# Start-up transposes reordered with one evacuation moved from the vector to the scalar engine, and a tail of extra float32r matmuls after the last down projection

A Trainium2 kernel in raw Bass, reviewed for correctness before it was run.

## The reference

~~~python
import jax, jax.numpy as jnp
from jax import lax
import numpy as np
D_MODEL = 2048
BATCH = 1
SEQ = 256
DEPTH = 1
N_META = 16
D_MIX = D_MODEL
D_SC = D_MIX // 2
D_CF = D_MIX - D_SC
SC_WIDTH = 3
CF_WIDTH = 31
D_IN = 3 * D_SC + 2 * D_CF
D_FF = 5632
FFN_RES_SCALE = 0.5
EPS = 1e-6
kernel_name = "hymba_parallel_shortconv_conformer_macaron"
def rmsnorm(x, g):
    xf = x.astype(jnp.float32)
    y = xf * lax.rsqrt(jnp.mean(xf * xf, axis=-1, keepdims=True) + EPS)
    return (y * g.astype(jnp.float32)).astype(x.dtype)
def layernorm(x, g, b):
    xf = x.astype(jnp.float32)
    mu = jnp.mean(xf, axis=-1, keepdims=True)
    var = jnp.mean(jnp.square(xf - mu), axis=-1, keepdims=True)
    y = (xf - mu) * lax.rsqrt(var + EPS)
    return (y * g.astype(jnp.float32) + b.astype(jnp.float32)).astype(x.dtype)
def causal_dwconv(x, w):
    k, c = w.shape
    return lax.conv_general_dilated(
        x, w.astype(x.dtype)[:, None, :], window_strides=(1,), padding=[(k - 1, 0)],
        dimension_numbers=("NWC", "WIO", "NWC"), feature_group_count=c)
def swiglu(h, w_gate, w_up, w_down):
    return (jax.nn.silu(h @ w_gate) * (h @ w_up)) @ w_down
def setup_inputs(seed: int = 0) -> dict:
    key = jax.random.key(seed)
    ks = jax.random.split(key, 24)
    f32 = jnp.float32
    nrm = lambda k, shape, scale: (jax.random.normal(k, shape, f32) * scale).astype(f32)
    gain = lambda k, shape: 1.0 + 0.05 * jax.random.normal(k, shape, f32)
    L = DEPTH
    return {
        "x": jax.random.normal(ks[0], (BATCH, SEQ, D_MODEL), f32),
        "meta_tokens": nrm(ks[1], (N_META, D_MODEL), 1.0),
        "ffn1_norm": gain(ks[2], (L, D_MODEL)),
        "ffn1_w_gate": nrm(ks[3], (L, D_MODEL, D_FF), D_MODEL ** -0.5),
        "ffn1_w_up": nrm(ks[4], (L, D_MODEL, D_FF), D_MODEL ** -0.5),
        "ffn1_w_down": nrm(ks[5], (L, D_FF, D_MODEL), D_FF ** -0.5),
        "mix_norm": gain(ks[6], (L, D_MODEL)),
        "w_in": nrm(ks[7], (L, D_MODEL, D_IN), D_MODEL ** -0.5),
        "b_in": nrm(ks[8], (L, D_IN), 0.02),
        "conv_sc_w": nrm(ks[9], (L, SC_WIDTH, D_SC), SC_WIDTH ** -0.5),
        "conv_cf_w": nrm(ks[10], (L, CF_WIDTH, D_CF), CF_WIDTH ** -0.5),
        "conv_cf_b": nrm(ks[11], (L, D_CF), 0.02),
        "ln_cf_g": gain(ks[12], (L, D_CF)),
        "ln_cf_b": nrm(ks[13], (L, D_CF), 0.02),
        "w_out": nrm(ks[14], (L, D_MIX, D_MODEL), D_MIX ** -0.5),
        "ffn2_norm": gain(ks[15], (L, D_MODEL)),
        "ffn2_w_gate": nrm(ks[16], (L, D_MODEL, D_FF), D_MODEL ** -0.5),
        "ffn2_w_up": nrm(ks[17], (L, D_MODEL, D_FF), D_MODEL ** -0.5),
        "ffn2_w_down": nrm(ks[18], (L, D_FF, D_MODEL), D_FF ** -0.5),
        "final_norm": gain(ks[19], (D_MODEL,)),
    }
def token_mixing(h, w_in, b_in, conv_sc_w, conv_cf_w, conv_cf_b, ln_cf_g, ln_cf_b, w_out):
    u = h @ w_in + b_in.astype(h.dtype)
    b_sc = u[..., :D_SC]
    c_sc = u[..., D_SC:2 * D_SC]
    v_sc = u[..., 2 * D_SC:3 * D_SC]
    a_cf = u[..., 3 * D_SC:3 * D_SC + D_CF]
    g_cf = u[..., 3 * D_SC + D_CF:]
    y_sc = b_sc * causal_dwconv(c_sc * v_sc, conv_sc_w)
    z = a_cf * jax.nn.sigmoid(g_cf)
    z = causal_dwconv(z, conv_cf_w) + conv_cf_b.astype(z.dtype)
    y_cf = jax.nn.silu(layernorm(z, ln_cf_g, ln_cf_b))
    return jnp.concatenate([y_sc, y_cf], axis=-1) @ w_out
def reference(x, meta_tokens, ffn1_norm, ffn1_w_gate, ffn1_w_up, ffn1_w_down, mix_norm, w_in, b_in,
              conv_sc_w, conv_cf_w, conv_cf_b, ln_cf_g, ln_cf_b, w_out,
              ffn2_norm, ffn2_w_gate, ffn2_w_up, ffn2_w_down, final_norm):
    bsz = x.shape[0]
    meta = jnp.broadcast_to(meta_tokens.astype(x.dtype)[None], (bsz, N_META, x.shape[-1]))
    hs = jnp.concatenate([meta, x], axis=1)
    for l in range(DEPTH):
        hs = hs + FFN_RES_SCALE * swiglu(rmsnorm(hs, ffn1_norm[l]), ffn1_w_gate[l], ffn1_w_up[l], ffn1_w_down[l])
        hs = hs + token_mixing(rmsnorm(hs, mix_norm[l]), w_in[l], b_in[l], conv_sc_w[l], conv_cf_w[l],
                               conv_cf_b[l], ln_cf_g[l], ln_cf_b[l], w_out[l])
        hs = hs + FFN_RES_SCALE * swiglu(rmsnorm(hs, ffn2_norm[l]), ffn2_w_gate[l], ffn2_w_up[l], ffn2_w_down[l])
    out = rmsnorm(hs, final_norm)
    return out[:, N_META:]
_drawn_inputs = setup_inputs
def setup_inputs(seed=0):
    import zlib
    import numpy as np
    out = dict(_drawn_inputs(seed))
    spreads = {}
    factors = {'b_in': 2.828, 'conv_cf_b': 4.561, 'ln_cf_g': 2.959, 'ln_cf_b': 8.0, 'ffn2_norm': 3.503}
    for name, (base, spread) in spreads.items():
        noise = np.random.default_rng([zlib.crc32(name.encode()), seed]).standard_normal(out[name].shape)
        drawn = base * np.exp(spread * noise) if base else spread * noise
        out[name] = __import__('jax').numpy.asarray(drawn.astype(out[name].dtype))
    for name, factor in factors.items():
        out[name] = (out[name] * factor).astype(out[name].dtype)
    return out
~~~

## The kernel before

This version passed the check below.

Parts that the change does not touch are left out, as marked.

~~~python
from contextlib import ExitStack
import concourse.bass as bass
from concourse import mybir
ALU = mybir.AluOpType
ACT = mybir.ActivationFunctionType
F32 = mybir.dt.float32
F32R = mybir.dt.float32r
P = 128
EPS = 1e-6
BLOCK = 1024
RING = 4
BANK = 512
SET = 4
def build(nc, x, meta_tokens, ffn1_norm, ffn1_w_gate, ffn1_w_up, ffn1_w_down, mix_norm, w_in, b_in,
          conv_sc_w, conv_cf_w, conv_cf_b, ln_cf_g, ln_cf_b, w_out,
          ffn2_norm, ffn2_w_gate, ffn2_w_up, ffn2_w_down, final_norm, out):
    D = x.shape[2]
    SEQ = x.shape[1]
    META = meta_tokens.shape[0]
    T = META + SEQ
    FF = ffn1_w_gate.shape[2]
    KD = D // P
    KF = FF // P
    DS = conv_sc_w.shape[2]
    KS = DS // P
    SCW = conv_sc_w.shape[1]
    CFW = conv_cf_w.shape[1]
    PAD = CFW - 1 - META
    HALVES = SEQ // P
    ALL = slice(0, T)
    KEPT = slice(META, T)
    G_FF = KF // 2
    G_D = KD // SET
    G_MIX = KS // 2
    G_B = KS // SET
    N_GU = 2 * KD // 4
    N_DOWN = KF // 2
    N_B = KD // 2
    N_OUT = KS // 2
# ... lines 40 to 50 left out
    with ExitStack() as ctx:
        def sb(name, shape, dt=F32):
            return ctx.enter_context(nc.sbuf_tensor(name, shape, dt))
        def sem(name):
            return ctx.enter_context(nc.semaphore(name))
        ps = ctx.enter_context(nc.psum_tensor("ps", [P, 2 * SET, BANK], F32))
        ROW_BLOCK, BUFFER = T, 4 * T
# ... lines 58 to 81 left out
        x_sums, meta_sum = tok[:, 0:3, :].rearrange("p s h -> p h s"), tok[:, 3, 0:1]
        def at(name, offset, shape, dt=F32):
            return nc.alloc_sbuf_tensor_at(name, shape, dt, offset=offset)
        sum_hi = at("sum_hi", sq_at, [P, T], F32R)
        sum_lo = at("sum_lo", sq_at + 4 * T, [P, T], F32R)
        x_hi = at("x_hi", x_at, [P, KD, T], F32R)
        x_lo = at("x_lo", x_at + 4 * KD * T, [P, KD, T], F32R)
        x2_hi = at("x2_hi", x_at + 0, [P, KD, SEQ], F32R)
        x2_lo = at("x2_lo", x_at + 0 + 4 * KD * SEQ, [P, KD, SEQ], F32R)
        def weights(name, rows, pitch, shift):
            n = BLOCK // rows
            lead = shift(0) % 32 // 4
            both = [[at(f"{name}_{part}{s}", w_at + 4 * (BUFFER * (RING * b + s) - lead) + shift(s),
                        [P, rows, pitch], F32R)[:, :, lead:lead + n] for s in range(RING)]
                    for b, part in enumerate(("hi", "lo"))]
            assert all(shift(s) + 4 * ((rows - 1) * pitch + n) <= 4 * BUFFER for s in range(RING))
            return both
        NEAR = SEQ + -(-(SCW - 1) // 4) * 4
        w_rows = weights("w_rows", 4, ROW_BLOCK, lambda s: 0)
        w_class = [weights(f"w_class{q}_", 4, 256, lambda s: 256 // 4 * q) for q in range(4)]
        w_same = [weights(f"w_same{q}_", 2, BANK, lambda s: 256 // 4 * q) for q in range(4)]
        w_kept = [weights(f"w_kept{q}_", 2, BANK, lambda s: 256 // 4 * q + 4 * META) for q in range(4)]
        w_next = {q: weights(f"w_next{q}_", 2, BANK + META, lambda s: 256 // 4 * q) for q in (0, 2)}
        down_rows = []
        for q in (0, 2):
            up, down = list(range(q, KF, 4)), list(range(q + 1, KF, 4))[::-1]
            turn_at = up + down
            down_rows += [tuple(sorted(turn_at[t:t + 2])) for t in range(0, len(turn_at), 2)]
        assert sorted(k for pair in down_rows for k in pair) == list(range(KF))
        assert all(b - a in (1, 4) for a, b in down_rows)
        b_rows = [(k, k + 4) for q in range(4) for k in (q, q + 8)]
        assert len(b_rows) == N_B
        def block_weights(phase, g, i):
            s = slot(phase, g, i)
            if phase in ("gu1", "ag"):
                both = w_rows if isinstance(g, int) and g == 0 else w_class[i // 2]
            elif phase == "down1":
                a, b = down_rows[i]
                both = w_same[a % 4] if b == a + 4 else w_next[a % 4]
            elif phase == "b":
                both = w_kept[b_rows[i][0] % 4]
            else:
                both = w_class[0] if phase in ("cv", "gu2") else w_same[0]
            return both[0][s], both[1][s]
        def raw_rows(phase, s):
            return raw[s][:, :].rearrange("p (c n) -> p c n", c=4 if phase in ("gu1", "ag", "cv", "gu2") else 2)
        o_tok = at("o_tok", x_at, [P, HALVES, D])
        gain_tok = at("gain_tok", x_at + 4 * HALVES * D, [P, D])
        sq_tok = at("sq_tok", x_at + 4 * (HALVES + 1) * D, [P, HALVES, BANK])
        a1_hi = at("a_hi", a_at, [P, KF, T], F32R)
        a1_lo = at("a_lo", a_at + 4 * KF * T, [P, KF, T], F32R)
        a2_both = at("a2_both", a_at + 64, [P, 2, KF, SEQ], F32R)
        a_of = {"gu1": (a1_hi, a1_lo),
                "gu2": (a2_both[:, 0, :, :], a2_both[:, 1, :, :])}
        x_tok = at("x_tok", a_at, [P, HALVES, D])
        m_rows = at("m_rows", a_at + 4 * HALVES * D, [P, HALVES, P])
        par_rows = at("par_rows", a_at + 4 * (HALVES + 1) * D, [P, 4, P])
        gain_rows = at("gain_rows", a_at + 4 * (HALVES + 1) * D + 16 * P, [KD, P])
        tile_bytes = 4 * SEQ
        mix_at = a_at + 0
        y_both = at("y_both", mix_at, [P, 2, 2 * KS, SEQ], F32R)
        y_hi, y_lo = y_both[:, 0, :, :], y_both[:, 1, :, :]
        y_f = at("y_f", mix_at + 4 * KS * tile_bytes, [P, KS, SEQ])
        cs = at("cs", mix_at + 5 * KS * tile_bytes, [P, KS, SEQ])
        zc = at("zc", mix_at + 6 * KS * tile_bytes, [P, KS, SEQ])
        z = at("z", mix_at + 7 * KS * tile_bytes, [P, KS, PAD + T])
        ln_at = mix_at + 7 * KS * tile_bytes + 4 * KS * (PAD + T)
        ln_sum = at("ln_sum", ln_at, [P, SEQ])
        ln_mu = at("ln_mu", ln_at + tile_bytes, [P, SEQ])
        ln_rstd = at("ln_rstd", ln_at + 2 * tile_bytes, [P, SEQ])
        zd = at("zd", ln_at + 3 * tile_bytes, [P, 2, SEQ])
        PRODUCTS = 6
        tap_product = at("tap_product", ln_at + 5 * tile_bytes, [P, PRODUCTS, 2, SEQ])
        assert ln_at + (5 + 2 * PRODUCTS) * tile_bytes <= a_at + 4 * 2 * KF * T
        rows0 = [("mix", mix_norm[0], KD), ("ffn2", ffn2_norm[0], KD),
                 ("cf_b", conv_cf_b[0], KS), ("ln_g", ln_cf_g[0], KS),
# ... lines 158 to 176 left out
        block_used = sem("block_used")
        emptied = sem("emptied")
        gain_loaded, gain_turned, gain_ready = sem("gain_loaded"), sem("gain_turned"), sem("gain_ready")
        par_loaded, x_loaded = sem("par_loaded"), [sem(f"x_loaded{i}") for i in range(4)]
# ... lines 181 to 184 left out
        ones_set, ident_zero, ident_set = sem("ones_set"), sem("ident_zero"), sem("ident_set")
        par_turned, par_ready, x_turned = sem("par_turned"), sem("par_ready"), sem("x_turned")
        nth_sum = {"start": 1, "down1": 2, "ln_mean": 3, "ln_var": 4, "out_cf": 5}
        gain_of = {"start": "ffn1", "down1": "mix", "out_cf": "ffn2"}
# ... lines 189 to 193 left out
            {n: sem(f"{what}_{n}") for n in ("gu1", "gu2")}
            for what in ("silu_ready", "prod_ready", "ahi_ready", "alo_ready"))
        pad_set, sig_ready, z_ready = sem("pad_set"), sem("sig_ready"), sem("z_ready")
        c_ready, cv_ready, sc_step = sem("c_ready"), sem("cv_ready"), sem("sc_step")
        cf_step, ln_added = sem("cf_step"), sem("ln_added")
        cf_first, cf_second, cf_product = sem("cf_first"), sem("cf_second"), sem("cf_product")
        sc_first = sem("sc_first")
        gain_spread, tile_done = sem("gain_spread"), sem("tile_done")
        sums_set, tok_read = sem("sums_set"), sem("tok_read")
        last_var_sum, last_var = sem("last_var_sum"), sem("last_var")
        last_sd = sem("last_sd")
        last_newton = [sem(f"last_newton{h}") for h in range(HALVES)]
        ysc_ready, ysc_hi, ysc_lo = sem("ysc_ready"), sem("ysc_hi"), sem("ysc_lo")
        ln_mean_done, ln_mu_set, centred = sem("ln_mean_done"), sem("ln_mu_set"), sem("centred")
        ln_sq, ln_var_sum, ln_var_done = sem("ln_sq"), sem("ln_var_sum"), sem("ln_var_done")
        ln_folded, gain_halved = sem("ln_folded"), sem("gain_halved")
        ln_var, ln_sd, ln_newton, normed = sem("ln_var"), sem("ln_sd"), sem("ln_newton"), sem("normed")
        ycf_ready, ycf_hi, ycf_lo = sem("ycf_ready"), sem("ycf_hi"), sem("ycf_lo")
        o_scaled, o_scaled_s, stored = sem("o_scaled"), sem("o_scaled_s"), sem("stored")
        sums_begun = sem("sums_begun")
        ident_doubled = sem("ident_doubled")
        res_turned, res_copied, res_added = sem("res_turned"), sem("res_copied"), sem("res_added")
        def before_block(phase, g, i):
            return block0[phase] + i + n_blocks[phase] * g
        def slot(phase, g, i):
            return (n_blocks[phase] * g + i) % RING if isinstance(g, int) else i % RING
        def turn(phase, g, i):
            if isinstance(g, int):
                return (block0[phase] + n_blocks[phase] * g + i) // RING
            return (block0[phase] + i) // RING + n_blocks[phase] // RING * g
        def banks_before(phase, g):
            return KD + SET * group0[phase] + SET * g
        def previous(phase, g):
            if not isinstance(g, int) or g > 0:
                return phase, g - 1
            return (before[phase], n_groups[before[phase]] - 1) if phase in before else ("", 0)
        def over_all_but_two(engine, phase, body):
            n = n_groups[phase]
            body(0, 0)
            body(1, 1)
            if n > SET:
                with engine.Fori(2, n, 2) as g:
                    body(g, 0)
# ... lines 237 to 256 left out
        STEPS = CFW - 1
# ... lines 258 to 273 left out
        HALF_BLOCK = slice(0, 2), slice(2, 4)
# ... lines 275 to 366 left out
        def _(pe):
            def turn_pair(q):
                if q % 2 == 0:
                    pe.wait_ge(x_loaded[q // 2], 16)
                if q >= 3:
                    pe.wait_ge(emptied, 2 * (q - 2))
                for c in (2 * q, 2 * q + 1):
                    for h in range(HALVES):
                        at_col = c % 2 * SEQ + h * P
                        m = pe.transpose(ps[:, 4 + q % 3, at_col:at_col + P], x_tok[:, h, c * P:(c + 1) * P],
                                         ident[:, :])
                m.then_inc(x_turned, 2)
            def start_between(i):
                if i in (0, 1, 3):
                    for q in {0: (2, 3), 1: (4, 5), 3: (6, 7)}[i]:
                        turn_pair(q)
                if i == 5:
                    pe.wait_ge(par_loaded, 16 * (len(rows0) + 4))
                    pe.wait_ge(emptied, KD)
                    for s in range(4):
                        pe.transpose(ps[:, 4, s * P:s * P + n_rows[s]], par_rows[0:n_rows[s], s, :],
                                     ident[0:n_rows[s], 0:n_rows[s]]).then_inc(par_turned, 1)
            pe.wait_ge(ones_set, 1)
            def keep_warm(n):
                for _ in range(n):
                    pe.matmul(ps[:, 0, 0:P], ones[:, :], ones[:, :], start=True, stop=True)
            keep_warm(7)
            pe.wait_ge(ident_set, 1)
            pe.wait_ge(gain_loaded, 16)
            pe.transpose(ps[:, 3, 0:KD], gain_rows[:, :], ident[0:KD, 0:KD]).then_inc(gain_turned, 1)
            keep_warm(3)
            turn_pair(0)
            pe.wait_ge(meta_loaded, 16 * HALVES)
            for h in range(HALVES):
                m = pe.transpose(ps[:, 7, h * P:(h + 1) * P], m_rows[:, h, :], ident[:, :])
            m.then_inc(meta_turned, 1)
            turn_pair(1)
            keep_warm(4)
            def product(bank, n, w_high, w_low, act_high, act_low, first, last):
                dst = ps[:, bank, 0:n]
                pe.matmul(dst, w_high, act_high, start=first, stop=False)
                pe.matmul(dst, w_high, act_low, start=False, stop=False)
                return pe.matmul(dst, w_low, act_high, start=False, stop=last)
            def start_group(phase, g):
                if phase != "gu1" or not isinstance(g, int) or g > 0:
                    pe.wait_ge(emptied, banks_before(phase, g) - SET)
            def start_block(phase, g, i):
                pe.wait_ge(lo_ready, before_block(phase, g, i) + 1)
            def sum_over_partitions(dst, toks):
                pe.matmul(dst, ones_r[:, :], sum_hi[:, toks], start=True, stop=False)
                return pe.matmul(dst, ones_r[:, :], sum_lo[:, toks], start=False, stop=True)
            def square_sums(norm, phase):
                pe.wait_ge(sum_low, nth_sum[norm])
                sum_over_partitions(ps[:, 7, 0:width[phase]], tokens(phase)).then_inc(stats_done[norm], 1)
                pe.wait_ge(stats_done[norm], 1)
            def paired(phase, norm):
                toks = tokens(phase)
                def body(g, parity):
# ... lines 425 to 490 left out
            def last_group(g):
                if g == 0:
                    pe.wait_ge(emptied, banks_before("gu2", G_FF - 1))
                else:
                    pe.wait_ge(res_copied, HALVES * g)
# ... lines 496 to 508 left out
                for i in range(split):
# ... lines 510 to 515 left out
                    if i == N_DOWN // 2 and g < G_D - 1:
                        if g == 0:
                            pe.wait_ge(emptied, banks_before("down2", 0))
                        for h in range(HALVES):
                            for j in range(SET):
# ... lines 521 to 523 left out
                    if i == N_DOWN // 2 and g == G_D - 1:
                        pe.wait_ge(ident_doubled, 1)
                        for h in range(HALVES):
                            for j in range(SET):
                                pe.matmul(ps[:, HALVES * g + h, j * P:(j + 1) * P],
                                          res[:, SET * g + j, META + h * P:META + (h + 1) * P], ident[:, :],
                                          start=False, stop=False)
                if split < N_DOWN:
# ... lines 532 to 537 left out
            def layernorm_sums(b):
                if b == 6:
                    pe.wait_ge(sum_low, nth_sum["ln_mean"])
                    pe.wait_ge(emptied, banks_before("out_sc", 1))
                    sum_over_partitions(ps[:, 0, SEQ:2 * SEQ], slice(0, SEQ)).then_inc(ln_mean_done, 1)
                    pe.wait_ge(ln_mean_done, 1)
                if b == 10:
                    pe.wait_ge(sum_low, nth_sum["ln_var"])
                    pe.wait_ge(emptied, banks_before("out_sc", 2))
                    sum_over_partitions(ps[:, SET, SEQ:2 * SEQ], slice(0, SEQ)).then_inc(ln_var_done, 1)
                    pe.wait_ge(ln_var_done, 1)
                if b == 7:
                    pe.wait_ge(ln_mu_set, 1)
                if b == 11:
                    pe.wait_ge(ln_var, 1)
            paired("gu1", "start")
            for g in range(G_D):
                pairs_group("down1", g, down_rows, a1_hi, a1_lo)
            paired("ag", "down1")
            paired("cv", None)
            for g in range(G_B):
                pairs_group("b", g, b_rows, x_hi, x_lo)
            pe.wait_ge(block_used, block0["out_sc"])
            for g in range(G_D):
                single_group("out_sc", g, g % 2, y_hi, y_lo, 0, slice(0, SEQ), KS,
                             ysc_lo, lambda i: i + 1, layernorm_sums)
            for g in range(G_D):
                single_group("out_cf", g, g % 2, y_hi, y_lo, KS, slice(0, SEQ), KS,
                             ycf_lo, lambda i: i // 2 + 1)
            paired("gu2", "out_cf")
            for g in range(G_D):
                last_group(g)
        @block.scalar
        def _(act):
            act.dma_start(gain_rows[0:KD, :], ffn1_norm[0].rearrange("(r p) -> r p", p=P)).then_inc(gain_loaded, 16)
            def high(phase, g, i):
                s = slot(phase, g, i)
                act.wait_ge(raw_loaded[s], 16 * turn(phase, g, i) + (16 if s else 0))
                ahead = before_block(phase, g, i)
                if not isinstance(ahead, int) or ahead >= RING:
                    act.wait_ge(block_used, ahead - (RING - 1))
                act.activation(block_weights(phase, g, i)[0], raw_rows(phase, s), ACT.Copy).then_inc(hi_ready, 1)
            def operand(phase, norm, t):
                toks = tokens(phase)
                act.wait_ge(emptied, 2 * (t // 2) + 2 if norm == "start" else banks_before(norm, 0) + t + 1)
                dst = x2_hi[:, t, :] if phase == "gu2" else x_hi[:, t, toks]
                act.activation(dst, res[:, t, toks], ACT.Copy,
                               scale=param(gain_of[norm], t)).then_inc(xhi_ready[norm], 1)
            def square(phase, norm, t):
                toks = tokens(phase)
                if t >= 2:
                    act.wait_ge(sum_ready[norm], t - 1)
                act.activation(sq[:, t % 2, toks], res[:, t, toks], ACT.Square).then_inc(sq_ready[norm], 1)
            def token_squares(g, h):
                if g < G_D - 1:
                    act.wait_ge(res_added, HALVES * g + h + 1)
                    act.activation(sq_tok[:, h, :], o_tok[:, h, out_pieces[g]], ACT.Square,
                                   accum_out=tok_sums[:, h, g:g + 1]).then_inc(sums_set, 1)
                else:
                    act.activation(sq_tok[:, h, :], ps[:, HALVES * g + h, :], ACT.Square, scale=0.5,
                                   accum_out=tok_sums[:, h, g:g + 1]).then_inc(sums_set, 1)
            def residual(b):
                g, i = divmod(b, N_DOWN)
                if i == N_DOWN // 2 + RING and g < G_D - 1:
                    for h in range(HALVES):
                        act.wait_ge(res_turned, HALVES * g + h + 1)
                        act.activation(o_tok[:, h, out_pieces[g]], ps[:, HALVES * (g + 1) + h, :],
                                       ACT.Copy).then_inc(res_copied, 1)
            def root(norm, phase):
                act.wait_ge(var_ready[norm], 1)
                act.activation(step[:, 1, tokens(phase)], step[:, 0, tokens(phase)],
                               ACT.Sqrt).then_inc(sd_ready[norm], 1)
            def finish(now, phase, g, at_step):
                read = banks_before(phase, g) if phase else 0
                if phase in ("gu1", "gu2"):
                    w = width[phase]
                    if at_step == 0:
                        act.wait_ge(emptied, read + 2)
                        act.activation(t1[:, :, 0:w], t1[:, :, 0:w], ACT.Silu).then_inc(silu_ready[phase], 1)
                    if at_step == 1:
                        act.wait_ge(prod_ready[phase], g + 1)
                        act.activation(a_of[phase][0][:, bass.ds(2 * g, 2), 0:w], t2[:, :, 0:w],
                                       ACT.Copy).then_inc(ahi_ready[phase], 1)
                if phase == "down1" and at_step < 2:
                    for j in (0, 1) if at_step == 0 else (2, 3):
# ... lines 623 to 631 left out
                if phase == "ag" and at_step == 0:
                    act.wait_ge(emptied, read + 4)
                    for j in range(2):
                        act.activation(t2[:, j, :], t2[:, j, :], ACT.Sigmoid,
                                       bias=bias_in(4 * KS + 2 * g + j)).then_inc(sig_ready, 1)
                if phase == "cv" and at_step == 0:
                    act.wait_ge(emptied, read + 2)
                    for j in range(2):
                        act.activation(t1[:, j, 0:NEAR], t1[:, j, 0:NEAR], ACT.Identity,
# ... lines 641 to 652 left out
                if phase == "b" and at_step == 0:
                    for c in range(SET * g, SET * (g + 1), 2):
                        act.wait_ge(ysc_ready, c + 2)
                        act.activation(y_hi[:, c:c + 2, :], y_f[:, c:c + 2, :], ACT.Copy).then_inc(ysc_hi, 1)
            def conv_products(phase, b):
                for pair, n, q in steps_after(phase, b):
                    tiles = (2 * pair, 2 * pair + 1)
                    if n == 0:
# ... lines 661 to 663 left out
                        for c in tiles:
                            act.activation(zd[:, c % 2, :], z[:, c, 1:1 + SEQ], ACT.Copy,
                                           scale=cf_tap(1, c)).then_inc(cf_second, 1)
                    if n < STEPS - 1:
                        if q >= PRODUCTS:
                            act.wait_ge(cf_step, q - PRODUCTS + 1)
                        for c in tiles:
                            act.activation(tap_product[:, q % PRODUCTS, c % 2, :], z[:, c, 2 + n:2 + n + SEQ],
                                           ACT.Copy, scale=cf_tap(2 + n, c)).then_inc(cf_product, 1)
            def layernorm(b):
                if b == 10:
# ... lines 675 to 680 left out
                if b in (16, 18):
                    n = (b - 16) // 2
                    half = slice(SET * n, SET * (n + 1))
                    act.wait_ge(normed, n + 1)
                    for c in range(half.start, half.stop):
                        act.activation(y_f[:, c, :], zc[:, c, :], ACT.Silu, scale=param("ln_g", c),
                                       bias=param("ln_b", c)).then_inc(ycf_ready, 1)
                    act.wait_ge(ycf_ready, half.stop)
                    act.activation(y_hi[:, KS + half.start:KS + half.stop, :], y_f[:, half, :],
                                   ACT.Copy).then_inc(ycf_hi, 1)
            def square_x(h, half):
                act.wait_ge(x_loaded[2 * half + 1], 16)
                act.activation(t12[:, :, :].rearrange("p a t -> p (a t)")[:, 0:D // 2],
                               x_tok[:, h, half * (D // 2):(half + 1) * (D // 2)], ACT.Square,
                               accum_out=x_sums[:, h, half:half + 1]).then_inc(x_squared, 1)
            act.wait_ge(gain_turned, 1)
            act.activation(gain1[:, :], ps[:, 3, 0:KD], ACT.Copy).then_inc(gain_ready, 1)
            act.wait_ge(gain_ready, 1)
            act.wait_ge(first_loaded[0], 16)
            act.activation(w_rows[0][0][:, HALF_BLOCK[0], :], raw_rows("gu1", 0)[:, HALF_BLOCK[0], :],
                           ACT.Copy).then_inc(first_hi, 1)
            act.wait_ge(meta_ready, 1)
            for t in (0, 1):
                operand("gu1", "start", t)
            act.wait_ge(first_loaded[1], 16)
            act.activation(w_rows[0][0][:, HALF_BLOCK[1], :], raw_rows("gu1", 0)[:, HALF_BLOCK[1], :],
                           ACT.Copy).then_inc(hi_ready, 1)
            for t in (2, 3):
                operand("gu1", "start", t)
            high("gu1", 0, 1)
            for q in range(1, 4):
                high("gu1", 0, 2 * q)
                for t in range(4 * q, 4 * q + 4):
                    operand("gu1", "start", t)
                if q == 3:
                    high("gu1", 0, 7)
                if q == 1:
                    act.wait_ge(meta_loaded, 16 * HALVES)
                    act.activation(t12[:, 0, 0:HALVES * P], m_rows[:, :, :].rearrange("p h n -> p (h n)"),
                                   ACT.Square, accum_out=meta_sum).then_inc(x_squared, 1)
                    act.wait_ge(x_squared, 1)
                    square_x(0, 0)
                if q == 2:
# ... lines 724 to 732 left out
            for s in range(4):
                act.activation(par[:, s, 0:n_rows[s]], ps[:, 4, s * P:s * P + n_rows[s]],
                               ACT.Copy).then_inc(par_ready, 1)
            act.wait_ge(par_ready, 4)
            def phase_blocks(phase, norm=None, between=None):
# ... lines 738 to 773 left out
        def _(dve):
# ... lines 775 to 824 left out
            def finish(phase, g, at_step):
# ... lines 826 to 831 left out
                if phase in ("gu1", "ag", "cv", "gu2"):
                    if at_step == 0:
                        factor = over_two(rstd[:, toks], w)
                        dve.wait_ge(block_used, ended)
                        dve.tensor_tensor(t1[:, :, 0:w], ps[:, bank:bank + 2, 0:w], factor,
                                          ALU.mult).then_inc(emptied, 2)
                        dve.tensor_tensor(t2[:, :, 0:w], ps[:, bank + 2:bank + 4, 0:w], factor,
                                          ALU.mult).then_inc(emptied, 2)
                if phase in ("gu1", "gu2"):
                    if at_step == 1:
                        dve.wait_ge(silu_ready[phase], g + 1)
                        dve.wait_ge(emptied, read + 4)
                        dve.tensor_tensor(t2[:, :, 0:w], t1[:, :, 0:w], t2[:, :, 0:w],
                                          ALU.mult).then_inc(prod_ready[phase], 1)
# ... lines 846 to 850 left out
                if phase == "ag" and at_step == 1:
                    dve.wait_ge(emptied, read + 4)
                    for j in range(2):
                        c = 2 * g + j
# ... lines 855 to 857 left out
                if phase == "cv" and at_step == 1:
                    dve.wait_ge(emptied, read + 4)
                    for j in range(2):
                        c = 2 * g + j
# ... lines 862 to 874 left out
                if phase == "b" and at_step == 0:
                    dve.wait_ge(block_used, ended)
                    for c in range(SET * g, SET * (g + 1), 2):
                        half = bank + c % SET
                        dve.tensor_tensor(y_f[:, c:c + 2, :], ps[:, half:half + 2, 0:SEQ],
                                          over_two(rstd[:, toks], SEQ), ALU.mult).then_inc(emptied, 2)
                        dve.wait_ge(emptied, read + c % SET + 2)
                        for t in (c, c + 1):
                            dve.scalar_tensor_tensor(y_f[:, t, :], y_f[:, t, :], bias_in(t), cs[:, t, :],
# ... lines 884 to 888 left out
                if phase in ("down1", "out_sc", "out_cf"):
                    if at_step == 0:
                        dve.wait_ge(block_used, ended)
                        for j in range(SET):
                            t = SET * g + j
                            dve.scalar_tensor_tensor(res[:, t, toks], ps[:, bank + j, 0:w],
                                                     0.5 if phase == "down1" else 1.0, res[:, t, toks],
                                                     ALU.mult, ALU.add).then_inc(emptied, 1)
                    if phase == "out_cf" and at_step == 1:
                        for j in range(SET):
# ... lines 899 to 904 left out
                if phase == "down2" and at_step == 0:
                    dve.wait_ge(block_used, ended)
                    for h in range(HALVES):
                        piece = o_tok[:, h, out_pieces[g]]
                        dve.wait_ge(res_copied, HALVES * g + h + 1)
                        dve.scalar_tensor_tensor(piece, ps[:, HALVES * g + h, :], 0.5, piece, ALU.mult,
                                                 ALU.add).then_inc(res_added, 1)
                if phase == "down2" and at_step == 2:
                    for h in range(HALVES):
# ... lines 914 to 952 left out
            def layernorm(b):
                if b == 8:
                    dve.wait_ge(ln_mean_done, 1)
                    dve.tensor_scalar(ln_mu[:, :], ps[:, 0, SEQ:2 * SEQ], 1.0 / DS, None,
                                      ALU.mult).then_inc(ln_mu_set, 1)
                    dve.wait_ge(ln_mu_set, 1)
# ... lines 959 to 969 left out
                if b == 11:
                    dve.wait_ge(ln_var_done, 1)
                    dve.tensor_scalar(step[:, 0, 0:SEQ], ps[:, SET, SEQ:2 * SEQ], 1.0 / DS, EPS, ALU.mult,
                                      ALU.add).then_inc(ln_var, 1)
                if b == 13:
# ... lines 975 to 981 left out
                    norm_half(0)
                if b == 18:
                    low_y(1)
            def norm_half(n):
                half = slice(SET * n, SET * (n + 1))
                dve.tensor_tensor(zc[:, half, :], zc[:, half, :], over_two(ln_rstd[:, :], SEQ, SET),
                                  ALU.mult).then_inc(normed, 1)
            def low_y(n):
                half = slice(SET * n, SET * (n + 1))
                dve.wait_ge(ycf_hi, n + 1)
                dve.tensor_tensor(y_lo[:, KS + half.start:KS + half.stop, :], y_f[:, half, :],
                                  y_hi[:, KS + half.start:KS + half.stop, :].bitcast(F32),
                                  ALU.subtract).then_inc(ycf_lo, 1)
            def copy_pair(q):
                dve.wait_ge(x_turned, 2 * q + 2)
                dve.tensor_copy(res[:, 2 * q:2 * q + 2, META:T],
                                ps[:, 4 + q % 3, :].rearrange("p (c t) -> p c t", c=2)).then_inc(emptied, 2)
            copy_pair(0)
            dve.wait_ge(meta_turned, 1)
            dve.tensor_copy(res[:, :, 0:META],
                            ps[:, 7, 0:HALVES * P].rearrange("p (c t) -> p c t", t=META)).then_inc(meta_ready, 1)
            copy_pair(1)
            dve.wait_ge(first_hi, 1)
            dve.tensor_tensor(w_rows[1][0][:, HALF_BLOCK[0], :], raw_rows("gu1", 0)[:, HALF_BLOCK[0], :],
                              w_rows[0][0][:, HALF_BLOCK[0], :].bitcast(F32), ALU.subtract).then_inc(first_lo, 1)
            for t in (0, 1):
                operand("gu1", "start", t)
            dve.wait_ge(hi_ready, 1)
            dve.tensor_tensor(w_rows[1][0][:, HALF_BLOCK[1], :], raw_rows("gu1", 0)[:, HALF_BLOCK[1], :],
                              w_rows[0][0][:, HALF_BLOCK[1], :].bitcast(F32), ALU.subtract).then_inc(lo_ready, 1)
            for t in (2, 3):
                operand("gu1", "start", t)
            low("gu1", 0, 1)
            for q in range(1, 4):
                copy_pair(2 * q)
                copy_pair(2 * q + 1)
                low("gu1", 0, 2 * q)
                for t in range(4 * q, 4 * q + 4):
                    operand("gu1", "start", t)
                low("gu1", 0, 2 * q + 1)
            dve.wait_ge(ident_set, 1)
            dve.tensor_reduce(sq_sum[:, 0:META], ident[:, :].rearrange("p (c t) -> p t c", t=META),
                              mybir.AxisListType.X, ALU.add).then_inc(sum_ready["start"], 1)
            dve.wait_ge(x_squared, 1 + 2 * HALVES)
            dve.tensor_tensor(x_sums[:, :, 2], x_sums[:, :, 0], x_sums[:, :, 1],
                              ALU.add).then_inc(sum_ready["start"], 1)
            dve.wait_ge(sum_ready["start"], 2)
            dve.tensor_scalar(sq_sum[:, 0:META], sq_sum[:, 0:META], meta_sum, None,
                              ALU.mult).then_inc(sum_ready["start"], 1)
            for h in range(HALVES):
                dve.tensor_scalar(sq_sum[:, META + h * P:META + (h + 1) * P], ident[:, :], x_sums[:, h, 2:3], None,
                                  ALU.mult).then_inc(sum_ready["start"], 1)
            dve.tensor_copy(ones_r[:, :], ones[:, :]).then_inc(sum_high, 1)
            dve.wait_ge(sum_ready["start"], 5)
            split_sum(sq_sum[:, :], ALL, "start")
            parity_of = [0]
            def phase_blocks(phase, norm=None, between=None, first=None):
                def body(g, parity):
                    parity_of[0] = 1 - parity
                    for i in range(n_blocks[phase]):
                        if not (phase == "gu1" and isinstance(g, int) and g == 0):
                            low(phase, g, i)
                        if first:
                            first(n_blocks[phase] * g + i)
                        at_step = i - 3 if phase == "out_sc" and g == G_D - 1 else i - 2
                        if at_step in (0, 1, 2):
# ... lines 1048 to 1059 left out
                return body
            def run(phase, norm=None, between=None, first=None):
                over_all_but_two(dve, phase, phase_blocks(phase, norm, between, first))
            run("gu1", "start")
# ... lines 1064 to 1108 left out
_INS = ["x", "meta_tokens", "ffn1_norm", "ffn1_w_gate", "ffn1_w_up", "ffn1_w_down", "mix_norm", "w_in",
        "b_in", "conv_sc_w", "conv_cf_w", "conv_cf_b", "ln_cf_g", "ln_cf_b", "w_out",
        "ffn2_norm", "ffn2_w_gate", "ffn2_w_up", "ffn2_w_down", "final_norm"]
def kernel(**inputs):
# ... lines 1113 to 1117 left out
    for name in _INS:
        a = np.ascontiguousarray(inputs[name])
        arrays[f"in_{name}"] = a
        args.append(nc.dram_tensor(f"in_{name}", a.shape, mybir.dt.from_np(a.dtype), kind="ExternalInput").ap())
    out = nc.dram_tensor("out_y", inputs["x"].shape, F32, kind="ExternalOutput").ap()
# ... lines 1123 to 1125 left out
~~~

## The change

The start of the kernel is rebalanced. The tensor engine turns the second pair of token tiles before the meta rows, and the scalar engine, not the vector engine, copies that pair out of PSUM into `res`, which leaves the vector engine free for the meta rows and the first weight remainders.
At the end, once bank 0 has been read for the last time, the tensor engine runs five short batches of float32r matmuls over the finished activations, with different widths and start columns. Each batch is closed by the new semaphore `idle_done`. Their products are not used, and the output is meant to stay as before.

~~~diff
--- before.py
+++ after.py
@@ -129,8 +129,9 @@
         gain_tok = at("gain_tok", x_at + 4 * HALVES * D, [P, D])
         sq_tok = at("sq_tok", x_at + 4 * (HALVES + 1) * D, [P, HALVES, BANK])
         a1_hi = at("a_hi", a_at, [P, KF, T], F32R)
         a1_lo = at("a_lo", a_at + 4 * KF * T, [P, KF, T], F32R)
+        a2_line = at("a2_line", a_at + 64, [P, 2 * KF * SEQ], F32R)
         a2_both = at("a2_both", a_at + 64, [P, 2, KF, SEQ], F32R)
         a_of = {"gu1": (a1_hi, a1_lo),
                 "gu2": (a2_both[:, 0, :, :], a2_both[:, 1, :, :])}
         x_tok = at("x_tok", a_at, [P, HALVES, D])
@@ -211,8 +212,9 @@
         ycf_ready, ycf_hi, ycf_lo = sem("ycf_ready"), sem("ycf_hi"), sem("ycf_lo")
         o_scaled, o_scaled_s, stored = sem("o_scaled"), sem("o_scaled_s"), sem("stored")
         sums_begun = sem("sums_begun")
         ident_doubled = sem("ident_doubled")
+        idle_done = sem("idle_done")
         res_turned, res_copied, res_added = sem("res_turned"), sem("res_copied"), sem("res_added")
         def before_block(phase, g, i):
             return block0[phase] + i + n_blocks[phase] * g
         def slot(phase, g, i):
@@ -395,13 +397,13 @@
             pe.wait_ge(gain_loaded, 16)
             pe.transpose(ps[:, 3, 0:KD], gain_rows[:, :], ident[0:KD, 0:KD]).then_inc(gain_turned, 1)
             keep_warm(3)
             turn_pair(0)
+            turn_pair(1)
             pe.wait_ge(meta_loaded, 16 * HALVES)
             for h in range(HALVES):
                 m = pe.transpose(ps[:, 7, h * P:(h + 1) * P], m_rows[:, h, :], ident[:, :])
             m.then_inc(meta_turned, 1)
-            turn_pair(1)
             keep_warm(4)
             def product(bank, n, w_high, w_low, act_high, act_low, first, last):
                 dst = ps[:, bank, 0:n]
                 pe.matmul(dst, w_high, act_high, start=first, stop=False)
@@ -566,8 +568,15 @@
                              ycf_lo, lambda i: i // 2 + 1)
             paired("gu2", "out_cf")
             for g in range(G_D):
                 last_group(g)
+            pe.wait_ge(res_added, HALVES)
+            for n, (columns, first, times) in enumerate(((272, 48, 9), (272, 0, 9), (512, 48, 5), (128, 48, 8), (272, 32, 9))):
+                for _ in range(times):
+                    m = pe.matmul(ps[:, 0, 0:columns], a2_line[:, 16384:16384 + P],
+                                  a2_line[:, first:first + columns], start=True, stop=True)
+                m.then_inc(idle_done, 1)
+                pe.wait_ge(idle_done, n + 1)
         @block.scalar
         def _(act):
             act.dma_start(gain_rows[0:KD, :], ffn1_norm[0].rearrange("(r p) -> r p", p=P)).then_inc(gain_loaded, 16)
             def high(phase, g, i):
@@ -698,8 +707,12 @@
             act.wait_ge(gain_ready, 1)
             act.wait_ge(first_loaded[0], 16)
             act.activation(w_rows[0][0][:, HALF_BLOCK[0], :], raw_rows("gu1", 0)[:, HALF_BLOCK[0], :],
                            ACT.Copy).then_inc(first_hi, 1)
+            act.wait_ge(emptied, 2)
+            act.wait_ge(x_turned, 4)
+            act.activation(res[:, 2:4, META:T], ps[:, 5, :].rearrange("p (c t) -> p c t", c=2),
+                           ACT.Copy).then_inc(emptied, 2)
             act.wait_ge(meta_ready, 1)
             for t in (0, 1):
                 operand("gu1", "start", t)
             act.wait_ge(first_loaded[1], 16)
@@ -999,9 +1012,8 @@
             copy_pair(0)
             dve.wait_ge(meta_turned, 1)
             dve.tensor_copy(res[:, :, 0:META],
                             ps[:, 7, 0:HALVES * P].rearrange("p (c t) -> p c t", t=META)).then_inc(meta_ready, 1)
-            copy_pair(1)
             dve.wait_ge(first_hi, 1)
             dve.tensor_tensor(w_rows[1][0][:, HALF_BLOCK[0], :], raw_rows("gu1", 0)[:, HALF_BLOCK[0], :],
                               w_rows[0][0][:, HALF_BLOCK[0], :].bitcast(F32), ALU.subtract).then_inc(first_lo, 1)
             for t in (0, 1):
~~~

## The check

The check is the build for the chip, then a run in the instruction-level simulator with its race detector on. The run must end, and the outputs must be finite and agree with the reference within bounds. The ways it can end:

A. it passes
B. a data race: two accesses to the same memory (SBUF, PSUM or DRAM) that nothing orders, a PSUM bank conflict among them
C. a semaphore race: a wait that different increments can meet, or an increment or clear that is not ordered with a wait and can change what the wait sees
D. deadlock or hang: instructions wait on each other for ever, whether the build finds the cycle, the simulator stops, or the run times out
E. NaN or inf turns up in an output or on the way
F. wrong values: finite, but they differ from the reference by more than the check allows
G. a read of memory that was never written or still holds another tile's data, or an access out of bounds
H. the build refuses the kernel: no space, an operand or instruction that the hardware rules do not allow, or a check of the builder such as low-precision accumulation
I. the chip stops the program with an error

## The review, before the run

**`emptied` now has two incrementing engines.** This is the riskiest part, because PE reads the count as "pairs evacuated in order".
- DVE's `copy_pair(0)` brings it to 2. ACT waits `act.wait_ge(emptied, 2)` before its copy, so its increment takes 2 to 4 and cannot come first.
- DVE's next increment is `copy_pair(2)`, which follows its `operand("gu1", "start", t)` for t = 2, 3. ACT's `operand` for t = 2 waits `emptied >= 2*(2//2)+2 = 4`, then raises `xhi_ready`.
- DVE's operand needs `x_hi` to form the remainder, so it must wait for that increment. Its body is not shown, but no correct form omits the wait.
- The increments 2, 4, 6, …, 16 are therefore totally ordered, and the total is still `KD`. The later waits (`emptied >= KD`, and `banks_before`, which starts from `KD`) keep their meaning.

**PSUM banks 4 to 6 at the start.**
- Pair 1 goes to bank 4 + 1 % 3 = 5. ACT reads it after `act.wait_ge(x_turned, 4)`, the increment on the last transpose of `turn_pair(1)`.
- The next writer of bank 5 is `turn_pair(4)`, which waits `emptied >= 4`, exactly ACT's increment. `turn_pair(3)` waits for 2 and reuses bank 4, which DVE emptied.
- The meta transposes use bank 7, so ACT on 5, DVE on 4 and PE on 7 do not collide.

**`res`.**
- ACT writes `res[:, 2:4, META:T]` while DVE may be writing `res[:, :, 0:META]`. Nothing orders the two, but no element is shared.
- A detector using bounding ranges would object. The earlier version appears to have the same interleaving: PE reads `x_tok[:, 1, …]` of one chunk while later chunks covering both halves load. It passed.
- ACT reads tiles 2 and 3 after `emptied >= 4` and `meta_ready`. DVE reads them after `xhi_ready`. Later residual adds on DVE follow that.

**Deadlock at the start.** `turn_pair(1)` needs only `x_loaded[0]`, already waited for by pair 0. ACT issues `first_hi` before its new waits, so DVE's `wait_ge(first_hi, 1)` is served. DVE's meta copy needs only `meta_turned`. There is no cycle.

**Shapes.** `ps[:, 5, :]` as [P, 2, 256] matches `res[:, 2:4, 16:272]`. A scalar-engine Copy from PSUM into fp32 SBUF is already used for `gain1` and `o_tok`.

**Tail matmuls, bank 0.**
- `last_group(0)` fills banks 0 and 1. DVE reads them in `down2` and raises `res_added` once per half.
- `pe.wait_ge(res_added, HALVES)` means both were read. ACT's final squares read `HALVES*g + h` = 6 and 7 for g = 3, and the residual transposes use banks 2 to 7. No visible code reads bank 0 afterwards.
- The Trainium skill's PSUM page says that a starting matmul clears bits only in its own bank and quadrants, so banks 6 and 7 are untouched.

**Tail operands.**
- `a2_line` has 2·44·256 = 22528 columns at `a_at + 64`, the same bytes as `a2_both`. It ends at 64 + 90112, inside the 95744 bytes of `a1_hi` and `a1_lo`.
- Column 16384 is flat tile 64, which is low tile 20, columns 0 to 127. The moving range reaches 48 + 512 = 560, high tiles 0 to 2.
- Both were written in `gu2`, and PE consumed both in `last_group` after its waits. No overlay shown is written there during `down2`: `o_tok`, `gain_tok` and `sq_tok` live at `x_at`.
- Widths 272, 512 and 128 fit one 512-column bank. Both operands are float32r.

**`idle_done`.** One increment per batch, five batches, and waits 1 to 5 by the same engine. It is one more semaphore, and nothing visible suggests the semaphores are exhausted.

**Numerics.** The copies only change engine, and the tail products are discarded.

**Least trust.** The new handle `a2_line` is read under a name that no instruction writes. A builder that traces float32r producers by tensor name rather than by address might object. The two-engine use of `emptied` comes next, resting on the unshown DVE `operand`.

Chances: A 0.80, B 0.05, C 0.04, D 0.02, E 0.01, F 0.01, G 0.01, H 0.05, I 0.01.
Forecast: A.

## The result

The version read memory that it had not written, or went out of bounds.

~~~text
RuntimeError: Attempt to read data for sbuf tensor a2_line_180 (id: 157) accessed memory that's potentially conflicting with
  - a2_both_181 (line 84, 
~~~

## The repair

A later version passed the same check. Against the failing version:

~~~diff
--- before.py
+++ after.py
@@ -124,19 +124,18 @@
                 both = w_class[0] if phase in ("cv", "gu2") else w_same[0]
             return both[0][s], both[1][s]
         def raw_rows(phase, s):
             return raw[s][:, :].rearrange("p (c n) -> p c n", c=4 if phase in ("gu1", "ag", "cv", "gu2") else 2)
         o_tok = at("o_tok", x_at, [P, HALVES, D])
         gain_tok = at("gain_tok", x_at + 4 * HALVES * D, [P, D])
         sq_tok = at("sq_tok", x_at + 4 * (HALVES + 1) * D, [P, HALVES, BANK])
         a1_hi = at("a_hi", a_at, [P, KF, T], F32R)
         a1_lo = at("a_lo", a_at + 4 * KF * T, [P, KF, T], F32R)
-        a2_line = at("a2_line", a_at + 64, [P, 2 * KF * SEQ], F32R)
         a2_both = at("a2_both", a_at + 64, [P, 2, KF, SEQ], F32R)
         a_of = {"gu1": (a1_hi, a1_lo),
                 "gu2": (a2_both[:, 0, :, :], a2_both[:, 1, :, :])}
         x_tok = at("x_tok", a_at, [P, HALVES, D])
         m_rows = at("m_rows", a_at + 4 * HALVES * D, [P, HALVES, P])
         par_rows = at("par_rows", a_at + 4 * (HALVES + 1) * D, [P, 4, P])
         gain_rows = at("gain_rows", a_at + 4 * (HALVES + 1) * D + 16 * P, [KD, P])
         tile_bytes = 4 * SEQ
         mix_at = a_at + 0
@@ -566,20 +565,20 @@
             for g in range(G_D):
                 single_group("out_cf", g, g % 2, y_hi, y_lo, KS, slice(0, SEQ), KS,
                              ycf_lo, lambda i: i // 2 + 1)
             paired("gu2", "out_cf")
             for g in range(G_D):
                 last_group(g)
             pe.wait_ge(res_added, HALVES)
             for n, (columns, first, times) in enumerate(((272, 48, 9), (272, 0, 9), (512, 48, 5), (128, 48, 8), (272, 32, 9))):
                 for _ in range(times):
-                    m = pe.matmul(ps[:, 0, 0:columns], a2_line[:, 16384:16384 + P],
-                                  a2_line[:, first:first + columns], start=True, stop=True)
+                    m = pe.matmul(ps[:, 0, 0:columns], bass.AP(a2_both, 16384, [[2 * KF * SEQ, P], [1, P]]),
+                                  bass.AP(a2_both, first, [[2 * KF * SEQ, P], [1, columns]]), start=True, stop=True)
                 m.then_inc(idle_done, 1)
                 pe.wait_ge(idle_done, n + 1)
         @block.scalar
         def _(act):
             act.dma_start(gain_rows[0:KD, :], ffn1_norm[0].rearrange("(r p) -> r p", p=P)).then_inc(gain_loaded, 16)
             def high(phase, g, i):
                 s = slot(phase, g, i)
                 act.wait_ge(raw_loaded[s], 16 * turn(phase, g, i) + (16 if s else 0))
                 ahead = before_block(phase, g, i)
~~~

## Which parts matter

Each of these was run through the same check:

- only the part of the repair at lines 575 to 576 (from `m = pe.matmul(ps[:, 0, 0:columns], a2_line[:, 16384:16384 + P],`) of the failing version: passed the check

## Why

**The fault.** The change adds a second SBUF handle, `a2_line = at("a2_line", a_at + 64, [P, 2 * KF * SEQ], F32R)`. It covers exactly the bytes of `a2_both = at("a2_both", a_at + 64, [P, 2, KF, SEQ], F32R)`. The new tail matmuls take both operands from it: `a2_line[:, 16384:16384 + P]` and `a2_line[:, first:first + columns]`.

Those are its only uses, so no instruction ever writes through `a2_line`. The second FFN's activations reach these bytes through `a2_both`. `a_of` maps `"gu2"` to `a2_both[:, 0, :, :]` and `a2_both[:, 1, :, :]`, and the scalar engine writes the high part through `a_of[phase][0]`.

**How the message comes about.**
- After `last_group`, the tensor engine passes `pe.wait_ge(res_added, HALVES)` and issues the tail matmuls.
- A read through `a2_line` finds bytes that the simulator holds as data of `a2_both`.
- It refuses the read: "Attempt to read data for sbuf tensor a2_line_180 (id: 157) accessed memory that's potentially conflicting with" and then `a2_both_181`.

**It is not an out-of-bounds access.** With KF = 44 and SEQ = 256 a row holds 22528 elements. The stationary read ends at 16384 + 128 = 16512. The widest moving read ends at 48 + 512 = 560.

**What the repair does.** The operands become `bass.AP(a2_both, 16384, [[2 * KF * SEQ, P], [1, P]])` and `bass.AP(a2_both, first, [[2 * KF * SEQ, P], [1, columns]])`. The partition step is 22528 elements, one full row of `a2_both`, and the offsets and counts are the old ones. Each matmul therefore reads the same addresses as before, now under the handle that wrote them.

A flat pattern is useful because a range such as 48 to 320 crosses the 256-element tile boundary. One slice of the four-dimensional handle does not name such a range.

**Which lines matter.** The run with only the two operand lines replaced passed, with `a2_line` still declared. So the reads through `a2_line` are the cause, and the unused overlapping declaration did no harm here. Deleting the declaration is tidying.

The other parts of the change stay in the repaired version, which passed. These are `turn_pair(1)` ahead of the meta transposes, the scalar engine's copy of bank 5, the shared `emptied`, the tail's `idle_done`, and the reuse of bank 0. None of them has to do with this failure.

**Cure or silence.** At the level of addresses nothing changes, so the repair does not mend a wrong value. It names the true owner of the data, which is what the simulator's rule asks for. The rule is useful elsewhere, because it can catch a stale overlay whose bytes hold other data.

**What stays open.** The message is cut off after `(line 84,`, so further conflicting tensors may have been listed. It does not say which operand or which of the five batches was refused. A flattening `rearrange` of `a2_both` would presumably serve too (not run).

## On a chip

Only the checker objects, as far as the evidence goes; no chip run is shown. The Trainium skill's SBUF page says that an operand is a start address with steps and counts, so a tensor's name does not reach the instruction. By the code, both versions read the same bytes, and the tail's products are discarded.

## The review in hindsight

The review pointed at the right place and gave the right reason: "The new handle `a2_line` is read under a name that no instruction writes." It then tied this to a builder that traces float32r producers, put 0.05 on H and 0.01 on G, and forecast A.

The step that went wrong is in "Tail operands", where the uninitialised-read question was closed with "the same bytes as `a2_both`" and "Both were written in `gu2`". That assumes the simulator judges a read by address alone and not by which tensor's data the bytes hold.

The code gave a warning before any run. `a2_line` is new, and the diff holds all of its uses: one declaration and two read operands. The other overlays on which the printed lines show both accesses are written and read under one handle. The weight views come from `block_weights` for the scalar engine's write, and `a_of` hands out `a2_both` itself. A handle that is read and never written deserved the main share of the failure chances, under G.

The conclusions on `emptied`, bank 5, `res`, bank 0 and `idle_done` held. All of that code remains in the version that passed.

## What to carry to other kernels

When a change adds another handle over existing SBUF bytes, list who writes through that handle. If nobody does, the simulator can refuse its reads, even though the bytes were written and ordered under another name. To read the same data in a different shape, build an access pattern on the tensor that wrote it, with dim 0 stepping exactly one row and the later dims staying inside that row, and check that the reads are still ordered after the writes. The overlapping declaration alone was harmless in this kernel, as the partial run shows.
